# A change to a kernel

A Trainium2 kernel in raw Bass. Each change is traced through the code before it is run; then its result is given, and at the end why.

## The inputs

From the reference program:

~~~python
D_MODEL = 1024
BATCH = 1
SEQ = 512
DEPTH = 2
GRID_W = 64
CTX_LEN = 256
HEAD_DIM = 64
BLOCK = 128
EPS = 1e-6
ROPE_THETA = 10000.0
NEG_INF = -1e30
A_HEADS = 4
A_KV_HEADS = 2
WINDOW = 128
B_HEADS = 4
B_Q_RANK = 192
B_KV_RANK = 128
B_NOPE = 64
B_ROPE = 32
B_V = 64
C_HEADS = 4
C_QK = 32
C_V = 64
D_HEADS = 4
D_KV_HEADS = 2
N_EXPERTS = 16
CAPACITY_FACTOR = 2
D_EXPERT = 1024
A_COLS = A_HEADS * HEAD_DIM + 2 * A_KV_HEADS * HEAD_DIM
B_COLS = B_Q_RANK + B_KV_RANK + B_ROPE
C_COLS = 4 * C_HEADS * C_QK + C_HEADS * C_V
D_COLS = D_HEADS * HEAD_DIM + 2 * D_KV_HEADS * HEAD_DIM
IN_COLS = A_COLS + B_COLS + C_COLS + D_COLS
COL_SPLITS = (A_COLS, A_COLS + B_COLS, A_COLS + B_COLS + C_COLS)
MIX_WIDTH = A_HEADS * HEAD_DIM + B_HEADS * B_V + C_HEADS * C_V + D_HEADS * HEAD_DIM
kernel_name = "hybrid_parallel_heads_diffusion_block"
_drawn_inputs = setup_inputs
def setup_inputs(seed: int = 0) -> dict:
    key = jax.random.key(seed)
    ks = jax.random.split(key, 24)
    D, L = D_MODEL, DEPTH
    def nrm(i, shape, s):
        return jax.random.normal(ks[i], shape, jnp.float32) * s
    def gain(i, shape):
        return 1.0 + nrm(i, shape, 0.02)
    return {
        "x": nrm(0, (BATCH, SEQ, D), 1.0),
        "c": nrm(1, (BATCH, D), 1.0),
        "ctx": nrm(2, (BATCH, CTX_LEN, D), 1.0),
        "c_ctx": nrm(3, (D,), 1.0),
        "w_mod": nrm(4, (L, D, 6 * D), 0.5 * D ** -0.5),
        "b_mod": nrm(5, (L, 6 * D), 0.02),
        "g_attn": gain(6, (L, D)),
        "g_ffn": gain(7, (L, D)),
        "w_in": nrm(8, (L, D, IN_COLS), D ** -0.5),
        "a_sink": nrm(9, (L, A_HEADS), 0.5),
        "b_q_norm": gain(10, (L, B_Q_RANK)),
        "b_w_uq": nrm(11, (L, B_Q_RANK, B_HEADS * (B_NOPE + B_ROPE)), B_Q_RANK ** -0.5),
        "b_kv_norm": gain(12, (L, B_KV_RANK)),
        "b_w_ukv": nrm(13, (L, B_KV_RANK, B_HEADS * (B_NOPE + B_V)), B_KV_RANK ** -0.5),
        "c_lambda": nrm(14, (L, 4, C_QK), 0.1),
        "c_subln": gain(15, (L, C_V)),
        "d_q_norm": gain(16, (L, HEAD_DIM)),
        "d_k_norm": gain(17, (L, HEAD_DIM)),
        "w_out": nrm(18, (L, MIX_WIDTH, D), MIX_WIDTH ** -0.5),
        "w_router": nrm(19, (L, D, N_EXPERTS), D ** -0.5),
        "w_gate": nrm(20, (L, N_EXPERTS, D, D_EXPERT), D ** -0.5),
        "w_up": nrm(21, (L, N_EXPERTS, D, D_EXPERT), D ** -0.5),
        "w_down": nrm(22, (L, N_EXPERTS, D_EXPERT, D), D_EXPERT ** -0.5),
        "g_final": gain(23, (D,)),
    }
def setup_inputs(seed=0):
    import zlib
    import numpy as np
    out = dict(_drawn_inputs(seed))
    spreads = {}
    factors = {'g_attn': 8.0,
     'g_ffn': 5.832,
     'a_sink': 8.0,
     'b_q_norm': 8.0,
     'b_w_uq': 2.691,
     'b_kv_norm': 8.0,
     'c_lambda': 2.997,
     'c_subln': 8.0,
     'd_q_norm': 8.0,
     'd_k_norm': 8.0,
     'g_final': 2.905}
    for name, (base, spread) in spreads.items():
        noise = np.random.default_rng([zlib.crc32(name.encode()), seed]).standard_normal(out[name].shape)
        drawn = base * np.exp(spread * noise) if base else spread * noise
        out[name] = __import__('jax').numpy.asarray(drawn.astype(out[name].dtype))
    for name, factor in factors.items():
        out[name] = (out[name] * factor).astype(out[name].dtype)
    return out
~~~

## The kernel

This version passes the check below. Parts that the changes do not touch are left out, as marked.

~~~python
import math
from contextlib import ExitStack
import concourse.bass as bass
import numpy as np
from concourse import mybir
f32 = mybir.dt.float32
u32 = mybir.dt.uint32
ALU = mybir.AluOpType
ACT = mybir.ActivationFunctionType
AX = mybir.AxisListType
P = 128
D, L = 1024, 2
KD = D // P
CTX, LAT = 256, 512
TC, TL = CTX // P, LAT // P
TT = TC + TL
NTOK = CTX + LAT
EPS = 1e-6
NEG = -1e30
GRID_W = 64
HD = 64
B_NOPE, B_ROPE, B_QR, B_KVR = 64, 32, 192, 128
B_QK = B_NOPE + B_ROPE
C_QK = 32
IN_COLS = 2144
NE, FE = 16, 1024
# ... lines 27 to 34 stand in the diff
SCALE = [HD ** -0.5] * 4 + [B_QK ** -0.5] * 4 + [C_QK ** -0.5] * 8 + [HD ** -0.5] * 4
KTILE = [0] * 4 + [1, 2, 3, 4] + [5] * 4 + [6] * 4 + [7] * 4
LAST_SLOT = [0, 1, 2, 3, 4, 5, 6, 7, 9, 11, 13, 15, 16, 17, 18, 19]
# ... lines 38 to 57 left out
def attention_plan(tiles):
# ... lines 59 to 61 left out
    for s in range(n + LAG + 2):
        v = ready.get(s)
        i, at = divmod(s, SLOTS)
        jobs = []
        if at in QT_AT and i + 1 < len(tiles):
# ... lines 67 to 72 left out
        mult = None
        if v is not None or s >= n:
            mult, waiting = waiting, v
        plan.append((s if s < n else None, v, mult, jobs))
    last = len(tiles) - 1
# ... lines 78 to 84 left out
ACT_DONE = np.cumsum([uses_act(*s) for s in STEPS])
DVE_DONE = np.cumsum([uses_dve(*s) for s in STEPS])
def k_jobs(tau):
    out = []
    if 0 <= tau < NSTEP and SECTIONS[STEPS[tau][0]][0] in ("A", "C1", "D"):
        out.append(tau)
# ... lines 91 to 96 stand in the diff
    out = [("H", f) for f in range(KD)] + [("G", k) for k in range(KD)]
    return out + [("C", (t, h)) for h in range(2) for t in tiles]
def stage_of(st):
# ... lines 100 to 107 left out
def backbone_program(nc, A, out):
    ctx = ExitStack()
    with ctx:
        def sb(name, cols, dt=f32, rows=P):
            return ctx.enter_context(nc.sbuf_tensor(name, [rows, cols], dt))
        def sem(name):
            return ctx.enter_context(nc.semaphore(name))
        def view(tensor, p0, n, col, *dims):
            w = tensor.shape[1]
            return bass.AP(tensor, p0 * w + col, [[w, n], *[list(d) for d in dims]])
        X = sb("X", TT * D)
        ident = sb("ident", P)
        iota = sb("iota", LAT)
        mask = sb("mask", 2 * P)
        modrow = sb("modrow", L * 3 * 512)
        modcol = sb("modcol", L * 96)
        eff = sb("eff", L * 32)
        gtb = sb("gtb", 2 * D)
# ... lines 126 to 128 left out
        gcol = sb("gcol", L * 16)
# ... lines 130 to 133 left out
        wrt = sb("wrt", L * KD * NE)
# ... lines 135 to 137 left out
        scm = sb("scm", KD * 32)
# ... lines 139 to 149 left out
        ar = sb("arena", AR)
        LAMP = 22528
        M_RING = 6144
        FIN, FJ = 4096, 2048
        XN, HT0, WIN, PX = 0, 17664, 23808, 32000
        JUNK, T1, T2, T0 = PX, PX + 1024, PX + 1408, PX + 1792
        T1, T2, T0 = PX + 1024, PX + 1536, PX + 2048
        KN = PX + 2560
        BN = PX + 3328
        KR = PX + 3648
        CQT, CKVT = PX + 3744, PX + 4000
# ... lines 161 to 166 stand in the diff
        SW = (384, 256)
        RSTAGES = (2, 3)
        def places(l):
            at, p = RSTAGES[l] * QUAD * SLOT, {}
            for name, cols in (("XST", KD * SW[l]), ("HID", SW[l] // P * D), ("HIDT", KD * SW[l]), ("XG", SW[l] // P * D),
# ... lines 172 to 175 left out
            at = RSTAGES[l] * QUAD * SLOT
# ... lines 177 to 194 left out
        def bank(b, p0=0, n=P, col=0, w=512):
            t, c = BANKS[b]
            return t[p0:p0 + n, c + col:c + col + w]
        def bankv(b, p0, n, col, *dims):
            t, c = BANKS[b]
            return view(t, p0, n, c + col, *dims)
        s_const, s_x, s_bm = sem("consts_loaded"), sem("tokens_loaded"), sem("bias_loaded")
        s_bm0 = sem("bias_cleared")
        s_mused, s_scm, s_mrow, s_mT, s_mcol = (sem(n) for n in (
            "mod_slots_used", "silu_ready", "mod_row_ready", "mod_transposed", "mod_columns_ready"))
# ... lines 205 to 210 stand in the diff
        s_fin = sem("final_ready")
# ... lines 212 to 218 stand in the diff
            z.update(once)
        s_w = [sem(f"ring_slot{i}") for i in range(12)]
        def slot_filled(l, q, st, e):
# ... lines 222 to 227 left out
        NCONST = 7 + 12 * L
        rows = nc.dram_tensor("normed_rows", (NTOK, D), f32).ap()
        FP = [places(l) for l in range(L)]
        gfin = ar[:, XN:XN + D]
        @block.sync
# ... lines 233 to 238 stand in the diff
            load(iota[:, :], A["iota"], s_const)
            load(mask[:, :], A["mask"], s_const)
            load(rope[:, :], A["rope"], s_const)
            load(sinkn[:, :], A["a_sink"].rearrange("l h -> (l h)").partition_broadcast(P), s_const)
            for l in range(L):
                for h in range(4):
                    load(gD[:, l * 384 + h * 64:l * 384 + h * 64 + 64], A["d_q_norm"][l, :].partition_broadcast(P), s_const)
                for h in range(2):
                    load(gD[:, l * 384 + 256 + h * 64:l * 384 + 320 + h * 64], A["d_k_norm"][l, :].partition_broadcast(P), s_const)
                load(gC[:, l * 64:l * 64 + 64], A["c_subln"][l, :].partition_broadcast(P), s_const)
                load(gcol[:, l * 16:l * 16 + 8], A["g_attn"][l, :].rearrange("(k p) -> p k", p=P), s_const, True)
                load(gcol[:, l * 16 + 8:l * 16 + 16], A["g_ffn"][l, :].rearrange("(k p) -> p k", p=P), s_const, True)
# ... lines 251 to 276 stand in the diff
                    sp.wait_ge(Z[l - 1]["ffn_done"], l)
# ... lines 278 to 288 stand in the diff
                with sp.Fori(0, NQ) as q:
                    for st in range(12):
                        m, hf, kh = stage_of(st)
                        w = A[("w_gate", "w_up", "w_down")[m]][l]
                        sp.wait_ge(z["wused"], q * 12 + (st + 1))
# ... lines 294 to 298 left out
            sp.wait_ge(Z[L - 1]["ffn_done"], L)
            F = FP[L - 1]
            load(gfin, A["g_final"].partition_broadcast(P), s_x)
            for t in range(TL):
# ... lines 303 to 312 stand in the diff
                base = done
                with pool.Fori(0, n) as i:
                    pool.wait_ge(s_pin, i + (base + 1))
                    nc.gpsimd.tensor_tensor(pw[:, 8:16], pw[:, 0:8], pw[:, 16:24], ALU.pow).then_inc(s_pout, 1)
                done += n
            for l in range(L):
                z = Z[l]
                powers(1 + 2 * TT)
                pool.wait_ge(z["proj"], NSTEP)
# ... lines 322 to 324 left out
                pool.wait_ge(s_xd, 16 * (l * TT + len(TILES[l])))
                for q in range(NQ):
                    pool.wait_ge(z["want"], q + 1)
                    for i in range(nx):
                        c = 8 + q if i == 2 else 2 * q + i
                        nc.gpsimd.indirect_dma_start(
                            out=ar[:, F["XG"] + i * D:F["XG"] + (i + 1) * D], out_offset=None, in_=rows,
                            in_offset=bass.IndirectOffsetOnAxis(ap=LIU[:, c:c + 1], axis=0),
                            bounds_check=NTOK - 1).then_inc(z["xg"], 16)
            powers(1)
        @block.tensor
        def _(pe):
            def mm(o, lhsT, rhs, start=True, stop=True):
                return nc.tensor.matmul(o, lhsT, rhs, start=start, stop=stop)
# ... lines 339 to 382 stand in the diff
                        _, _, nq, ncol = SECTIONS[sec]
# ... lines 384 to 398 stand in the diff
                    if 0 <= b < TT:
                        pe.wait_ge(z["bn"], b + 1)
                        if b:
                            pe.wait_ge(z["btev"], b)
# ... lines 403 to 406 left out
                        tr(bank(5, col=256, w=P), ar[:, BN + 192:BN + 320]).then_inc(z["bt"], 1)
                    b = tau - 2
                    if 0 <= b < TT:
                        pe.wait_ge(z["btev"], b + 1)
                        if b:
                            pe.wait_ge(z["bsa"], b)
                            pe.wait_ge(z["bsd"], b)
# ... lines 414 to 420 left out
                        mm(bank(7), ar[:, CKVT:CKVT + P], wukv[:, :]).then_inc(z["bs"], 1)
                    for i in k_jobs(tau - 1):
                        n = K_ORDER.index(i)
                        name = SECTIONS[STEPS[i][0]][0]
                        pe.wait_ge(z["kn"], n + 1)
                        if n >= 2:
                            pe.wait_ge(z["kt"], n - 1)
# ... lines 428 to 434 left out
                        last.then_inc(z["kpe"], 1)
                tiles, mj = TILES[l], 0
                def job(kind, i, r):
# ... lines 438 to 441 left out
                    else:
                        pe.wait_ge(z["bsd"], TT)
                        pe.wait_ge(z["bsa"], TT)
# ... lines 445 to 463 left out
                    mj += 1
                pe.wait_ge(z["kt"], len(K_ORDER))
                pe.wait_ge(z["pact"], int(ACT_DONE[-1]))
# ... lines 467 to 475 stand in the diff
                            pe.wait_ge(z["P"], s - 1)
                        rows = 96 if 4 <= slot < 8 else P
                        qa = QT + i % 2 * SLOTS * P + slot * P
# ... lines 479 to 496 left out
                    if pv is not None:
# ... lines 498 to 502 left out
                        kt = keys_of(tiles[i], LAST_SLOT[u])
                        for n, k in enumerate(kt):
                            a, b = PT + pv % 2 * NTOK + n * P, VV + k * 768 + VCOL[u]
                            last = mm(psO[:, u % 4 * P:(u % 4 + 1) * P], ar[:, a:a + P], ar[:, b:b + P], n == 0, n == len(kt) - 1)
                        last.then_inc(z["O"], 1)
                    for j in jobs:
                        job(*j)
# ... lines 510 to 516 stand in the diff
                    t, g = tl[n // 2], n % 2
                    pe.wait_ge(z["fxn"], n // 2 + 1)
                    if n >= 4:
                        pe.wait_ge(z["fhtev"], n + 1)
                    for c in range(4):
                        a = F["XN2"] + (t - F["t0"]) * D + (4 * g + c) * P
                        last = tr(bank(n % 4, col=c * P, w=P), ar[:, a:a + P])
                    last.then_inc(z["fht"], 1)
                pe.wait_ge(z["fhtev"], 4 + 2 * len(tl))
                streams = [0, 1] if l == 0 else [0]
                for s in streams:
                    c0, n = ((CTX, LAT), (0, CTX))[s]
                    c0 -= F["t0"] * P
                    for k in range(KD):
                        last = mm(bank(s, 0, NE, 0, n), wrt[:, l * P + k * NE:l * P + (k + 1) * NE],
                                  ar[:, F["HT2"] + k * F["n"] + c0:F["HT2"] + k * F["n"] + c0 + n], k == 0, k == KD - 1)
# ... lines 533 to 536 left out
                last.then_inc(z["lt"], 1)
# ... lines 538 to 541 left out
                last.then_inc(z["at"], 1)
                for n in range(2):
                    pe.wait_ge(z["dup"], 2 * l + n + 1)
                    tr(bank(5 + n, 0, P, 0, 48), ar[0:48, F["DUP"] + n * P:F["DUP"] + n * P + P], 48).then_inc(z["dupT"], 1)
# ... lines 546 to 551 left out
                def read(q, n):
                    if JL[n][0] == "G":
                        pe.wait_ge(z["ja"], q * nact + (n - KD + 1 + KD))
# ... lines 555 to 579 left out
                def big(q, st):
                    m, hf, kh = stage_of(st)
                    b0 = 3 * (hf if m == 2 else m)
# ... lines 583 to 607 left out
                pe.wait_ge(z["ja"], KD)
                pe.sem_inc(z["want"], 1)
                def quad(q, final):
# ... lines 611 to 632 left out
                    if not final:
# ... lines 634 to 637 left out
                        pe.sem_inc(z["want"], 1)
# ... lines 639 to 665 left out
                pe.sem_inc(z["ffn_done"], 1)
        @block.scalar
        def _(act):
            def a_(o, i, f=ACT.Copy, **kw):
                return nc.scalar.activation(o, i, f, **kw)
            act.wait_ge(s_const, 16 * NCONST)
            a_(sc[:, :], sc[:, :], ACT.Silu).then_inc(s_silu, 1)
            act.wait_ge(s_lamx, 1)
            for l in range(L):
                a_(lam[:, l * 8 + 2:l * 8 + 4], lam[:, l * 8:l * 8 + 2], ACT.Exp).then_inc(s_lamx, 1)
# ... lines 676 to 699 stand in the diff
                for tau in range(NSTEP + 4):
# ... lines 701 to 707 stand in the diff
                        if name == "B":
                            if t:
                                act.wait_ge(z["bsq"], 2 * t if l == 0 else 2 * t - min(t, TC))
                            if not noq:
                                a_(ar[:, JUNK:JUNK + B_QR], bank(b, w=B_QR), ACT.Square, accum_out=ss[:, 6:7]).then_inc(z["bsq"], 1)
                            a_(ar[:, JUNK + 256:JUNK + 384], bank(b, col=B_QR, w=B_KVR), ACT.Square,
                               accum_out=ss[:, 7:8]).then_inc(z["bsq"], 1)
                            act.wait_ge(z["pdve"], t + 1)
                            act.sem_inc(z["pact"], 1)
                        elif name == "A":
                            last = a_(ar[:, v:v + P], bank(b, col=384, w=P))
                            if t < TC:
                                n = K_ORDER.index(tau)
                                act.wait_ge(z["kpe"], n - 1)
# ... lines 722 to 725 left out
                            last.then_inc(z["pact"], 1)
                            if t < TC:
                                act.wait_ge(z["pact"], int(ACT_DONE[tau]))
                                act.wait_ge(z["kn"], n)
                                act.sem_inc(z["kn"], 1)
                        elif name == "C1":
                            n = K_ORDER.index(tau)
                            act.wait_ge(z["kpe"], n - 1)
                            if not noq:
                                a_(ar[:, QN + t * QNW + QN_AT["C1"]:QN + t * QNW + QN_AT["C1"] + 256], bank(b, w=256))
                            a_(ar[:, KN + n % 2 * 384:KN + n % 2 * 384 + 256], bank(b, col=256, w=256)).then_inc(z["pact"], 1)
                            act.wait_ge(z["pact"], int(ACT_DONE[tau]))
                            act.wait_ge(z["kn"], n)
                            act.sem_inc(z["kn"], 1)
                        elif name == "C2":
                            a_(ar[:, v + 384:v + 640], bank(b, w=256)).then_inc(z["pact"], 1)
                        else:
                            a_(ar[:, v + 640:v + 768], bank(b, col=384, w=P))
                            q0 = 256 if noq else 0
                            if t:
                                act.wait_ge(z["dsq"], 2 * t)
                            a_(ar[:, SQ + q0:SQ + 384], bank(b, col=q0, w=384 - q0), ACT.Square).then_inc(z["dsq"], 1)
                            act.wait_ge(z["dsq"], 2 * t + 1)
                            act.sem_inc(z["pact"], 1)
                    b = tau - 1
                    if 0 <= b < TT:
                        act.wait_ge(z["bt"], b + 1)
                        if b:
                            act.wait_ge(z["bs"], b)
# ... lines 755 to 758 left out
                        a_(ar[:, CKVT:CKVT + P], bank(5, col=256, w=P), ACT.Identity,
                           scale=bgcol[:, l * 3 + 2:l * 3 + 3]).then_inc(z["btev"], 1)
                    b = tau - 2
                    if 0 <= b < TT:
                        n = K_ORDER.index(b)
                        act.wait_ge(z["bs"], b + 1)
                        if n >= 2:
                            act.wait_ge(z["kpe"], n - 1)
                        a_(view(ar, 0, P, KN + n % 2 * 384, (96, 4), (1, 64)), bankv(7, 0, P, 0, (128, 4), (1, 64)))
                        a_(view(ar, 0, P, VV + b * 768 + 128, (64, 4), (1, 64)), bankv(7, 0, P, 64, (128, 4), (1, 64))).then_inc(z["bsa"], 1)
                    for i in k_jobs(tau - 1):
                        n = K_ORDER.index(i)
                        sec, t = STEPS[i]
                        name = SECTIONS[sec][0]
                        kb = 3 + n % 2
                        act.wait_ge(z["kpe"], n + 1)
                        if name == "B":
                            last = a_(view(ar, 0, 96, KT + NTOK + t * P, (NTOK, 4), (1, P)), bankv(kb, 0, 96, 0, (P, 4), (1, P)))
                        elif name == "C1":
                            last = a_(view(ar, 0, P, KT + 5 * NTOK + t * P, (NTOK, 2), (1, P)), bankv(kb, 0, P, 0, (P, 2), (1, P)))
                        else:
                            k0 = KT + (0 if name == "A" else 7) * NTOK + t * P
# ... lines 781 to 786 stand in the diff
                        act.wait_ge(z["T"], v + 1)
                        if v >= 2:
                            act.wait_ge(z["O"], v - 1)
                        w = min(len(keys_of(tiles[i], LAST_SLOT[u])), 4) * P
                        a = PT + v % 2 * NTOK
                        a_(ar[:, a:a + w], psT[:, 0:w]).then_inc(z["PTa"], 1)
# ... lines 793 to 815 left out
                for n in range(4):
                    act.wait_ge(z["fht"], n + 1)
                    a_(gtb[:, n * 512:(n + 1) * 512], bank(n)).then_inc(z["fhtev"], 1)
                for n in range(len(tl) * 2):
                    t, g = tl[n // 2], n % 2
                    act.wait_ge(z["fht"], 4 + n + 1)
# ... lines 822 to 834 left out
                a_(ar[:, F["PRB"] + c0:F["PRB"] + TT * NE], ar[:, F["PRB"] + c0:F["PRB"] + TT * NE], ACT.Exp).then_inc(z["pe_ex"], 1)
# ... lines 836 to 838 left out
                def modulated(x, b):
# ... lines 840 to 845 left out
                    a_(ar[:, a:a + 256], bank(b, w=256), ACT.Identity, scale=eff[:, k:k + 1],
                       bias=modcol[:, m:m + 1]).then_inc(z["ja"], 1)
# ... lines 848 to 856 left out
                with act.Fori(0, NQ - 1) as q:
                    gated(q, 0)
                    gated(q, 1)
                    for x in range(KD):
                        act.wait_ge(z["jp"], q * NJ + (KD + x + 1))
# ... lines 862 to 864 left out
            for t in range(TL):
                act.wait_ge(Z[L - 1]["ffn_done"], L)
                if t:
                    act.wait_ge(s_fin0, t)
                a_(ar[:, FJ:FJ + D], X[:, (TC + t) * D:(TC + t + 1) * D], ACT.Square, accum_out=ss[:, t:t + 1]).then_inc(s_fin0, 1)
        @block.vector
        def _(dve):
# ... lines 872 to 874 left out
            def link(ins):
                chain[0] += 1
                ins.then_inc(s_dve, 1)
                dve.wait_ge(s_dve, chain[0])
            def rsqrt(sums, n, count):
                link(V.tensor_scalar(pw[:, 0:n], sums, 1.0 / count, EPS, ALU.mult, ALU.add))
                powers[0] += 1
                dve.sem_inc(s_pin, 1)
# ... lines 883 to 890 left out
            V.tensor_copy(view(scm, 0, P, 0, (1, 2), (32, KD)), view(sc, 0, P, 0, (KD, 2), (1, KD))).then_inc(s_scm, 1)
# ... lines 892 to 896 left out
            dve.sem_inc(s_lamx, 1)
            dve.wait_ge(s_lamx, 1 + L)
            for l in range(L):
                init = 0.8 - 0.6 * math.exp(-0.3 * l)
                link(V.tensor_tensor(lam[:, l * 8 + 4:l * 8 + 5], lam[:, l * 8 + 3:l * 8 + 4], lam[:, l * 8 + 2:l * 8 + 3], ALU.subtract))
                link(V.tensor_scalar(lam[:, l * 8 + 5:l * 8 + 6], lam[:, l * 8 + 4:l * 8 + 5], -init, None, ALU.add))
# ... lines 903 to 927 stand in the diff
                V.tensor_tensor(view(ar, 0, P, T1, (2 * half, heads), (half, 2), (1, half)),
                                src(0, (2 * half, heads), (half, 2), (1, half)),
                                view(rope, 0, P, c, (0, heads), (0, 2), (1, half)), ALU.mult)
# ... lines 931 to 934 left out
            for l in range(L):
                z = Z[l]
                dve.wait_ge(z["sq"], TT)
                rsqrt(ss[:, 0:TT], TT, D)
# ... lines 939 to 953 stand in the diff
                            dve.wait_ge(z["pact"], int(ACT_DONE[tau]))
                        def src(col, *dims, b=b):
                            return bankv(b, 0, P, col, *dims)
                        if name == "B":
                            dve.wait_ge(z["bsq"], 2 * (t + 1) if l == 0 else 2 * (t + 1) - min(t + 1, TC))
# ... lines 959 to 964 left out
                            if t:
                                dve.wait_ge(z["bt"], t)
# ... lines 967 to 969 left out
                            dve.sem_inc(z["bn"], 1)
# ... lines 971 to 976 left out
                            dve.sem_inc(z["pdve"], 1)
                        else:
# ... lines 979 to 982 left out
                            if name == "D":
                                q0 = 256 if noq else 0
                                hq = q0 // 64
                                dve.wait_ge(z["dsq"], 2 * t + 1)
# ... lines 987 to 989 left out
                                dve.sem_inc(z["dsq"], 1)
# ... lines 991 to 1000 left out
                            if n >= 2:
                                dve.wait_ge(z["kpe"], n - 1)
# ... lines 1003 to 1014 left out
                            dve.sem_inc(z["pdve"], 1)
                            if n:
                                dve.wait_ge(z["kn"], n)
                            dve.sem_inc(z["kn"], 1)
                    b = tau - 2
                    if 0 <= b < TT:
                        n = K_ORDER.index(b)
                        noq = l == L - 1 and b < TC
                        dve.wait_ge(z["bs"], b + 1)
# ... lines 1024 to 1032 left out
                        if n >= 2:
                            dve.wait_ge(z["kpe"], n - 1)
                        link(V.tensor_copy(view(ar, 0, P, KN + n % 2 * 384 + 64, (96, 4), (1, 32)),
                                           view(ar, 0, P, KR + b % 3 * 32, (0, 4), (1, 32))))
                        dve.sem_inc(z["bsd"], 1)
                        dve.wait_ge(z["bsa"], b + 1)
                        if n:
                            dve.wait_ge(z["kn"], n)
                        dve.sem_inc(z["kn"], 1)
                tiles, mj = TILES[l], 0
                dve.wait_ge(z["qz"], l + 1)
                def job(kind, i, r):
# ... lines 1045 to 1064 left out
                    else:
# ... lines 1066 to 1068 left out
                        V.tensor_tensor(X[:, x:x + 512], X[:, x:x + 512], bank(7), ALU.add).then_inc(z["me"], 1)
# ... lines 1070 to 1072 left out
                for s, v, pv, jobs in PLANS[l]:
                    if v is not None and 8 <= v % TURNS < 12:
# ... lines 1075 to 1083 left out
                        V.scalar_tensor_tensor(ar[:, a:a + n], ar[:, b:b + n], kk[:, 0:1], ar[:, a:a + n],
                                               ALU.mult, ALU.add).then_inc(z["mixed"], 1)
                    if s is not None:
                        i, slot = divmod(s, SLOTS)
                        par = i % 2 * SLOTS + slot
                        kt = keys_of(tiles[i], slot)
# ... lines 1090 to 1266 left out
def shape_constants():
    col = np.arange(P)
    before = np.where(col[None, :] >= col[:, None], 0.0, NEG)
    after = np.where(col[None, :] <= col[:, None], 0.0, NEG)
# ... lines 1271 to 1302 left out
~~~

## The check

Each version is built for the chip and then run in the instruction-level simulator with its race detector on. The run must end, and the outputs must be finite and agree with the reference within bounds. A version can fail by a data race, a semaphore race, a deadlock, NaN or inf, wrong values, a read of memory that it has not written, or a refusal by the build. The simulator fills memory that was never written with NaN and refuses most reads of bytes that still belong to an earlier tile.

## Change 1, to the kernel above

~~~diff
--- before.py
+++ after.py
@@ -27,8 +27,8 @@
 CAP_L, CAP_C = 2 * LAT // NE, 2 * CTX // NE
 QUAD = 4
 NQ = NE // QUAD
-SECTIONS = [("B", 512, B_QR, 352), ("A", 0, 256, 512), ("C1", 864, 256, 512),
-            ("C2", 1376, 0, 256), ("D", 1632, 256, 512)]
+SECTIONS = [("B", 512, B_QR, 352), ("A", 0, 256, 512), ("C2", 1376, 0, 256), ("C1", 864, 256, 512),
+            ("D", 1632, 256, 512)]
 STEPS = [(sec, t) for sec in range(len(SECTIONS)) for t in range(TT)]
 NSTEP = len(STEPS)
 SLOTS = 20
@@ -91,6 +91,12 @@
     if 0 <= tau - 2 < TT:
         out.append(tau - 2)
     return out
+MOD_CHUNKS = [(l, r, k) for l in range(L) for r in range(3) for k in range(KD)]
+MOD_AT = {(3 * g + i // 4, 2 * (i % 4) + 1): KD + g * KD + i for g in range(3 * L - 1) for i in range(KD)}
+MOD_STEP = {n: at for at, n in MOD_AT.items()}
+MOD_T_AT = {3 * g + 2: g + 1 for g in range(3 * L - 1)}
+MOD_ADD_AT = {3 * g + 1: g + 1 for g in range(3 * L - 1)}
+MOD_SLOTS = 3
 K_ORDER = [j for tau in range(NSTEP + 3) for j in k_jobs(tau)]
 def jobs_of_quad(with_ctx):
     tiles = list(range(TT)) if with_ctx else list(range(TC, TT))
@@ -161,6 +167,7 @@
         SQ = PX + 4128
         KT, VV, QN = 0, 6144, 10752
         QNW = 1152
+        MS1, MS2 = QN + 640, 5 * NTOK
         QN_AT = {"A": 0, "B": 256, "C1": 640, "D": 896}
         QT, WOUT, PB, PT, OS = 17664, 23808, 32000, 32000 + 3072, 22784
         RING, SLOT = 0, 2048
@@ -205,6 +212,7 @@
         s_silu = sem("silu_done")
         s_dve = sem("dve_chain")
         s_pin, s_pout = sem("pow_base_ready"), sem("pow_done")
+        s_eff = sem("gains_ready")
         s_lamx = sem("lambda_exponents")
         s_fin0 = sem("final_squares")
         s_out = sem("out_stored")
@@ -212,7 +220,7 @@
         s_xd = sem("rows_stored")
         def sems(l, names):
             return {n: sem(f"{n}_{l}") for n in names.split()}
-        Z = [sems(l, "sq xn ht htev gt gtev win0 win1 proj pact pdve dsq bsq bn bt btev bs bsa bsd kn kpe kt "
+        Z = [sems(l, "sq xn ht htev htevd gt gtev win0 win1 proj pact pdve dsq bsq bn bt btev bs bsa bsd kn kpe kt "
                      "S nb P mixed T PTa PTd O Og mj me fxn_sq fxn fht fhtev wused st jp ja jd silu prod y qd xg want gt0") for l in range(L)]
         once = {n: sem(n) for n in "wb wo qz lg lgev lt pe_ex prb at dup dupT ffn_done xready".split()}
         for z in Z:
@@ -233,6 +241,8 @@
         def _(sp):
             def load(dst, src, s, columns=False):
                 sp.dma_start(dst, src, allow_slow_non_contiguous=columns).then_inc(s, 16)
+            load(X[:, 0:TC * D].rearrange("p (t d) -> p t d", t=TC), A["ctx"][0].rearrange("(t p) d -> p t d", p=P), s_x)
+            load(X[:, TC * D:].rearrange("p (t d) -> p t d", t=TL), A["x"][0].rearrange("(t p) d -> p t d", p=P), s_x)
             load(sc[:, 0:KD], A["c"].rearrange("b (k p) -> p (b k)", p=P), s_const, True)
             load(sc[:, KD:2 * KD], A["c_ctx"].rearrange("(k p) -> p k", p=P), s_const, True)
             load(ident[:, :], A["ident"], s_const)
@@ -251,26 +261,31 @@
                 load(bgcol[0:96, l * 3:l * 3 + 2], A["b_q_norm"][l, :].rearrange("(k p) -> p k", p=96), s_const, True)
                 load(bgcol[:, l * 3 + 2:l * 3 + 3], A["b_kv_norm"][l, :].rearrange("(p k) -> p k", k=1), s_const, True)
                 load(ar[:, LAMP + l * 128:LAMP + l * 128 + 128], A["c_lambda"][l].rearrange("a b -> (a b)").partition_broadcast(P), s_const)
+            def mod_chunk(n):
+                l, r, k = MOD_CHUNKS[n]
+                w = A["w_mod"][l, k * P:(k + 1) * P, r * 2048:(r + 1) * 2048]
+                if n < KD:
+                    load(ar[:, M_RING + n * SLOT:M_RING + (n + 1) * SLOT], w, s_w[n])
+                    return
+                i = (n - KD) % MOD_SLOTS
+                if n - KD >= MOD_SLOTS:
+                    sp.wait_ge(s_mused, n - MOD_SLOTS + 1)
+                elif i:
+                    sp.wait_ge(s_mused, KD) if i == 1 else sp.wait_ge(Z[0]["ht"], 2 * TT)
+                if i == 0:
+                    load(gtb[:, :], w, s_w[n % 8])
+                elif i == 1:
+                    load(view(ar, 0, P, MS1, (QNW, 4), (1, 512)), w.rearrange("p (j n) -> p j n", j=4), s_w[n % 8])
+                else:
+                    load(ar[:, MS2:MS2 + SLOT], w, s_w[n % 8])
+            for n in range(KD):
+                mod_chunk(n)
             sp.wait_ge(s_bm0, 1)
             for j in range(4):
                 for s in range(2):
-                    load(view(ar, 32 * j + s, 1, PX, (1536, L), (512, 3), (1, 512)),
+                    load(view(modrow, 32 * j + s, 1, 0, (1536, L), (512, 3), (1, 512)),
                          A["b_mod"].rearrange("l (r j n) -> j l r n", r=3, j=4)[j:j + 1], s_bm)
-            def mod_chunk(n):
-                l, r, k = n // 24, n // 8 % 3, n % 8
-                if n >= 8:
-                    sp.wait_ge(s_mused, n - 7)
-                load(ar[:, M_RING + (n % 8) * SLOT:M_RING + (n % 8 + 1) * SLOT],
-                     A["w_mod"][l, k * P:(k + 1) * P, r * 2048:(r + 1) * 2048], s_w[n % 8])
-            for n in range(8):
-                mod_chunk(n)
-            load(X[:, 0:TC * D].rearrange("p (t d) -> p t d", t=TC), A["ctx"][0].rearrange("(t p) d -> p t d", p=P), s_x)
-            load(X[:, TC * D:].rearrange("p (t d) -> p t d", t=TL), A["x"][0].rearrange("(t p) d -> p t d", p=P), s_x)
-            for l in range(L):
-                load(wrt[:, l * P:(l + 1) * P].rearrange("p (k e) -> p k e", k=KD),
-                     A["w_router"][l].rearrange("(k p) e -> p k e", p=P), s_x)
-            for n in range(8, 48):
-                mod_chunk(n)
+            mod_next = [KD]
             for l in range(L):
                 z = Z[l]
                 if l:
@@ -278,11 +293,22 @@
                 load(wuq[0:96, :].rearrange("p (k n) -> p k n", k=2), A["b_w_uq"][l].rearrange("(k p) n -> p k n", p=96), z["wb"])
                 load(wukv[:, :], A["b_w_ukv"][l], z["wb"])
                 for sec, (_, c0, _, nc_) in enumerate(SECTIONS):
+                    while l == 0 and mod_next[0] < len(MOD_CHUNKS):
+                        n = mod_next[0]
+                        if sec < 2 or (n - MOD_SLOTS >= KD and MOD_STEP[n - MOD_SLOTS][0] >= (sec - 1) * TT):
+                            break
+                        mod_chunk(n)
+                        mod_next[0] += 1
                     if sec >= 2:
                         sp.wait_ge(z["proj"], (sec - 1) * TT)
                     at = WIN + sec % 2 * 4096
                     load(ar[:, at:at + KD * nc_].rearrange("p (k n) -> p k n", k=KD),
                          A["w_in"][l, :, c0:c0 + nc_].rearrange("(k p) n -> p k n", p=P), z[f"win{sec % 2}"])
+                if l == 0:
+                    assert mod_next[0] == len(MOD_CHUNKS)
+                    for k in range(L):
+                        load(wrt[:, k * P:(k + 1) * P].rearrange("p (k e) -> p k e", k=KD),
+                             A["w_router"][k].rearrange("(k p) e -> p k e", p=P), s_x)
                 sp.wait_ge(z["proj"], NSTEP)
                 load(ar[:, WOUT:WOUT + KD * D].rearrange("p (k n) -> p k n", k=KD),
                      A["w_out"][l].rearrange("(k p) n -> p k n", p=P), z["wo"])
@@ -303,10 +329,11 @@
                 sp.wait_ge(s_fin, t + 1)
                 load(out[0, t * P:(t + 1) * P, :], ar[:, FIN + t * D:FIN + (t + 1) * D], s_out)
             sp.wait_ge(s_out, 16 * TL)
+        PBANKS = (2, 3)
         POWS = [1 + 2 * TT + len(TILES[l]) + 1 for l in range(L)]
         @block.gpsimd
         def _(pool):
-            nc.gpsimd.memset(ar[:, PX:PX + L * 1536], 0.0).then_inc(s_bm0, 1)
+            nc.gpsimd.memset(modrow[:, :], 0.0).then_inc(s_bm0, 1)
             done = 0
             def powers(n):
                 nonlocal done
@@ -339,44 +366,49 @@
             def tr(o, in_, n=P):
                 return nc.tensor.transpose(o, in_, ident[0:n, 0:n])
             pe.wait_ge(s_scm, 1)
-            for n in range(48):
-                l, r, k = n // 24, n // 8 % 3, n % 8
+            def mod_mult(n):
                 pe.wait_ge(s_w[n % 8], 16 * (n // 8 + 1))
+                k = n % 8
+                if k == 0 and n:
+                    pe.wait_ge(s_mcol, n // 8)
                 for j in range(4):
-                    a = M_RING + (n % 8) * SLOT + j * 512
-                    last = mm(bank(l * 3 + r, 32 * j, 32), scm[:, k * 32:(k + 1) * 32], ar[:, a:a + 512], k == 0, k == 7)
+                    if n < KD:
+                        rhs = ar[:, M_RING + n * SLOT + j * 512:M_RING + n * SLOT + (j + 1) * 512]
+                    else:
+                        i = (n - KD) % MOD_SLOTS
+                        t, a = ((gtb, j * 512), (ar, MS1 + j * QNW), (ar, MS2 + j * 512))[i]
+                        rhs = t[:, a:a + 512]
+                    last = mm(bank(2, 32 * j, 32), scm[:, k * 32:(k + 1) * 32], rhs, k == 0, k == 7)
                 last.then_inc(s_mused, 1)
-            for n in range(6):
-                pe.wait_ge(s_mrow, n + 1)
-                if n >= 2:
-                    pe.wait_ge(s_mcol, n - 1)
+            def mod_transpose(g):
+                pe.wait_ge(s_mrow, g + 1)
                 for t in range(4):
-                    last = tr(bank(6 + n % 2, col=t * P, w=P), modrow[:, n * 512 + t * P:n * 512 + (t + 1) * P])
+                    last = tr(bank(2, col=t * P, w=P), modrow[:, g * 512 + t * P:g * 512 + (t + 1) * P])
                 last.then_inc(s_mT, 1)
+            for n in range(KD):
+                mod_mult(n)
             for l in range(L):
                 z = Z[l]
-                def gates(sec, got, sent, b0, before=()):
+                def gates(sec, sent, banks):
                     for n in range(4):
                         s, jj = n // 2, n % 2
-                        for w in before:
-                            w()
                         j = 2 * (sec % 2) + jj
-                        mm(bank(b0 + n), view(ident, 0, P, 32 * j + s, (0, P)),
+                        mm(bank(banks[n]), view(ident, 0, P, 32 * j + s, (0, P)),
                            modrow[:, l * 1536 + sec // 2 * 512:l * 1536 + sec // 2 * 512 + 512]).then_inc(z[sent], 1)
-                if l == 0:
-                    pe.wait_ge(s_mcol, 6)
-                gates(2, "gtev", "gt", 4)
                 for n in range(TT * 2):
                     t, g = n // 2, n % 2
+                    if l == 0 and n == 4:
+                        mod_transpose(0)
                     pe.wait_ge(z["xn"], t + 1)
                     if n >= 4:
-                        pe.wait_ge(z["htev"], n - 3)
+                        pe.wait_ge(z["htev" if g == 0 else "htevd"], t - 1)
                     for c in range(4):
                         a = XN + t * D + (4 * g + c) * P
-                        last = tr(bank(n % 4, col=c * P, w=P), ar[:, a:a + P])
+                        last = tr(bank(4 + n % 4, col=c * P, w=P), ar[:, a:a + P])
                     last.then_inc(z["ht"], 1)
-                pe.wait_ge(z["htev"], TT * 2)
-                pe.wait_ge(z["gtev"], 4)
+                pe.wait_ge(z["htev"], TT)
+                pe.wait_ge(z["htevd"], TT)
+                NB = PBANKS[l]
                 for tau in range(NSTEP + 4):
                     if tau < NSTEP:
                         sec, t = STEPS[tau]
@@ -384,15 +416,19 @@
                         skip = nq if (l == L - 1 and t < TC) else 0
                         if t == 0:
                             pe.wait_ge(z[f"win{sec % 2}"], 16 * (sec // 2 + 1))
-                        if tau >= 3:
-                            if ACT_DONE[tau - 3]:
-                                pe.wait_ge(z["pact"], int(ACT_DONE[tau - 3]))
-                            if DVE_DONE[tau - 3]:
-                                pe.wait_ge(z["pdve"], int(DVE_DONE[tau - 3]))
+                        if tau >= NB:
+                            if ACT_DONE[tau - NB]:
+                                pe.wait_ge(z["pact"], int(ACT_DONE[tau - NB]))
+                            if DVE_DONE[tau - NB]:
+                                pe.wait_ge(z["pdve"], int(DVE_DONE[tau - NB]))
                         for k in range(KD):
                             a = WIN + sec % 2 * 4096 + k * ncol
                             h = HT0 + k * NTOK + t * P
-                            last = mm(bank(tau % 3, col=skip, w=ncol - skip), ar[:, h:h + P], ar[:, a + skip:a + ncol],
+                            if l == 0 and (tau, k) in MOD_AT:
+                                mod_mult(MOD_AT[tau, k])
+                            if l == 0 and k == 4 and tau in MOD_T_AT:
+                                mod_transpose(MOD_T_AT[tau])
+                            last = mm(bank(tau % NB, col=skip, w=ncol - skip), ar[:, h:h + P], ar[:, a + skip:a + ncol],
                                       k == 0, k == KD - 1)
                         last.then_inc(z["proj"], 1)
                     b = tau - 1
@@ -467,9 +503,12 @@
                 pe.wait_ge(z["pdve"], int(DVE_DONE[-1]))
                 for r in range(3):
                     job("Q", 0, r)
+                gates(2, "gt", (4, 5, 6, 3))
                 for s, v, pv, jobs in PLANS[l]:
                     if s is not None:
                         i, slot = divmod(s, SLOTS)
+                        if s == 1:
+                            pe.wait_ge(z["gtev"], 4)
                         if slot == 0:
                             pe.wait_ge(z["me"], 3 if i == 0 else 7 * i - 1)
                         if s >= 2:
@@ -510,7 +549,7 @@
                 pe.wait_ge(z["me"], mj)
                 pe.sem_inc(z["wused"], RSTAGES[l])
                 F = FP[l]
-                gates(5, "", "fht", 0)
+                gates(5, "fht", (0, 1, 2, 3))
                 pe.wait_ge(z["fhtev"], 4)
                 tl = TILES[l]
                 for n in range(len(tl) * 2):
@@ -676,24 +715,21 @@
             for l in range(L):
                 z = Z[l]
                 if l == 0:
-                    act.wait_ge(s_x, 16 * 4)
+                    act.wait_ge(s_x, 16 * 2)
                 else:
                     act.wait_ge(Z[l - 1]["ffn_done"], l)
-                act.wait_ge(s_mrow, 6)
                 for t in range(TT):
                     if t:
                         act.wait_ge(z["sq"], t)
                     a_(ar[:, JUNK:JUNK + D], X[:, t * D:(t + 1) * D], ACT.Square, accum_out=ss[:, t:t + 1]).then_inc(z["sq"], 1)
-                for n in range(TT * 2):
-                    t, g = n // 2, n % 2
-                    if n == 0:
-                        act.wait_ge(s_mcol, 7)
-                    act.wait_ge(z["ht"], n + 1)
+                for t in range(TT):
+                    if t == 0:
+                        act.wait_ge(s_eff, 1 + l)
+                    act.wait_ge(z["ht"], 2 * t + 1)
                     s = 0 if t >= TC else 1
-                    for c in range(4):
-                        k = 4 * g + c
+                    for k in range(4):
                         h = HT0 + k * NTOK + t * P
-                        last = a_(ar[:, h:h + P], bank(n % 4, col=c * P, w=P), ACT.Identity,
+                        last = a_(ar[:, h:h + P], bank(4 + 2 * (t % 2), col=k * P, w=P), ACT.Identity,
                                   scale=eff[:, l * 32 + s * 8 + k:l * 32 + s * 8 + k + 1],
                                   bias=modcol[:, l * 96 + s * 8 + k:l * 96 + s * 8 + k + 1])
                     last.then_inc(z["htev"], 1)
@@ -701,7 +737,7 @@
                     if tau < NSTEP and uses_act(*STEPS[tau]):
                         sec, t = STEPS[tau]
                         name = SECTIONS[sec][0]
-                        b = tau % 3
+                        b = tau % PBANKS[l]
                         noq = l == L - 1 and t < TC
                         act.wait_ge(z["proj"], tau + 1)
                         v = VV + t * 768
@@ -781,6 +817,9 @@
                             last = a_(ar[:, k0:k0 + P], bank(kb, w=P))
                         last.then_inc(z["kt"], 1)
                 tiles = TILES[l]
+                for n, b in enumerate((4, 5, 6, 3)):
+                    act.wait_ge(z["gt"], n + 1)
+                    a_(gtb[:, n * 512:(n + 1) * 512], bank(b)).then_inc(z["gtev"], 1)
                 for s, v, pv, jobs in PLANS[l]:
                     if v is not None:
                         i, u = divmod(v, TURNS)
@@ -903,25 +942,26 @@
                 link(V.tensor_scalar(gC[:, l * 64:l * 64 + 64], gC[:, l * 64:l * 64 + 64], 1 - init, None, ALU.mult))
                 link(V.tensor_copy(view(sink, 0, P, l * 8, (2, 2), (1, 2)), view(sinkn, 0, P, l * 4, (1, 2), (2, 2))))
                 link(V.tensor_scalar(sink[:, l * 8 + 4:l * 8 + 8], sink[:, l * 8:l * 8 + 4], -1.0, None, ALU.mult))
-            dve.wait_ge(s_bm, 16 * 8)
-            for n in range(6):
-                dve.wait_ge(s_mused, 8 * (n + 1))
-                V.tensor_tensor(modrow[:, n * 512:(n + 1) * 512], bank(n), ar[:, PX + n * 512:PX + (n + 1) * 512],
+            def mod_rows(g):
+                dve.wait_ge(s_bm, 16 * 8)
+                dve.wait_ge(s_mused, KD * (g + 1))
+                V.tensor_tensor(modrow[:, g * 512:(g + 1) * 512], modrow[:, g * 512:(g + 1) * 512], bank(2),
                                 ALU.add).then_inc(s_mrow, 1)
-            for n in range(6):
-                l, r = n // 3, n % 3
-                dve.wait_ge(s_mT, n + 1)
+            def mod_columns(g):
+                l, r = divmod(g, 3)
+                dve.wait_ge(s_mT, g + 1)
                 for s in range(2):
                     last = V.tensor_copy(view(modcol, 0, P, l * 96 + 2 * r * 16 + s * 8, (16, 2), (4, 2), (1, 4)),
-                                         bankv(6 + n % 2, 0, P, s, (64, 2), (32, 2), (P, 4)))
+                                         bankv(2, 0, P, s, (64, 2), (32, 2), (P, 4)))
                 last.then_inc(s_mcol, 1)
-            dve.wait_ge(s_mcol, 6)
-            for l in range(L):
-                for f in range(2):
-                    last = V.scalar_tensor_tensor(view(eff, 0, P, l * 32 + f * 16, (8, 2), (1, 8)),
-                                                  view(modcol, 0, P, l * 96 + (1 + 3 * f) * 16, (8, 2), (1, 8)), 1.0,
-                                                  view(gcol, 0, P, l * 16 + f * 8, (0, 2), (1, 8)), ALU.add, ALU.mult)
-            last.then_inc(s_mcol, 1)
+                if r != 1:
+                    f = r // 2
+                    dve.wait_ge(s_mcol, g + 1)
+                    link(V.scalar_tensor_tensor(view(eff, 0, P, l * 32 + f * 16, (8, 2), (1, 8)),
+                                                view(modcol, 0, P, l * 96 + (1 + 3 * f) * 16, (8, 2), (1, 8)), 1.0,
+                                                view(gcol, 0, P, l * 16 + f * 8, (0, 2), (1, 8)), ALU.add, ALU.mult))
+                    if f == 0:
+                        dve.sem_inc(s_eff, 1)
             def rot(src, srcw, half, heads, lt):
                 c = lt * 48 + (0 if half == 32 else 32)
                 w = TL * 48
@@ -939,15 +979,28 @@
                 for t in range(TT):
                     V.tensor_scalar(ar[:, XN + t * D:XN + (t + 1) * D], X[:, t * D:(t + 1) * D], pwr[:, t:t + 1], None,
                                     ALU.mult).then_inc(z["xn"], 1)
-                for n in range(4):
-                    dve.wait_ge(z["gt"], n + 1)
-                    V.tensor_copy(gtb[:, n * 512:(n + 1) * 512], bank(4 + n)).then_inc(z["gtev"], 1)
+                if l == 0:
+                    mod_rows(0)
+                    mod_columns(0)
+                for t in range(TT):
+                    dve.wait_ge(z["ht"], 2 * t + 2)
+                    s = 0 if t >= TC else 1
+                    for k in range(4, 8):
+                        h = HT0 + k * NTOK + t * P
+                        last = V.tensor_scalar(ar[:, h:h + P], bank(5 + 2 * (t % 2), col=(k - 4) * P, w=P),
+                                               eff[:, l * 32 + s * 8 + k:l * 32 + s * 8 + k + 1],
+                                               modcol[:, l * 96 + s * 8 + k:l * 96 + s * 8 + k + 1], ALU.mult, ALU.add)
+                    last.then_inc(z["htevd"], 1)
                 dve.wait_ge(z["ht"], 2 * TT)
                 for tau in range(NSTEP + 4):
+                    if l == 0 and tau in MOD_ADD_AT:
+                        mod_rows(MOD_ADD_AT[tau])
+                    if l == 0 and tau in MOD_T_AT:
+                        mod_columns(MOD_T_AT[tau])
                     if tau < NSTEP and uses_dve(*STEPS[tau]):
                         sec, t = STEPS[tau]
                         name = SECTIONS[sec][0]
-                        b, lt = tau % 3, t - TC
+                        b, lt = tau % PBANKS[l], t - TC
                         noq = l == L - 1 and t < TC
                         dve.wait_ge(z["proj"], tau + 1)
                         if name == "A":
~~~

### Trace

1. The hunks, in order.
- `SECTIONS`: C2 now comes before C1. Steps: B 0-5, A 6-11, C2 12-17, C1 18-23, D 24-29.
- New tables `MOD_CHUNKS`, `MOD_AT`, `MOD_STEP`, `MOD_T_AT`, `MOD_ADD_AT`, `MOD_SLOTS = 3`.
- `MS1 = 11392`, `MS2 = 3840`: staging areas inside QN and KT.
- New semaphores `s_eff`, `htevd`.
- Sync: X is loaded first; `b_mod` goes into `modrow`; chunks 8-47 go into `gtb`, MS1, MS2; `wrt` loads move late, still on `s_x`.
- `PBANKS = (2, 3)`; Pool clears `modrow`.
- PE: modulation uses bank 2; HT transposes use banks 4-7; `gates(2, ...)` moves behind the Q jobs, banks 4, 5, 6, 3.
- ACT: `s_x` wait is 32; evacuates k 0-3; copies gates into `gtb`.
- DVE: `mod_rows`, `mod_columns`, evacuates k 4-7.

2. Chunk schedule. `MOD_AT` puts n = 8+8g+i at step 3g+i//4, g = 0..4: chunks 8-15 at steps 0-1, chunks 40-47 at steps 12-13. Group g+1 is added at step 3g+1 and transposed at 3g+2, the last at step 14. On sync, sec 0 and 1 break at once. At sec 2 the loop stops when `MOD_STEP[n-3][0] >= 6`; chunk 24 is at step 6, so chunks 8-26 go out. At sec 3 the bound is 12, chunk 40, so 27-42 go out. At sec 4 the bound is 18, so 43-47 go out and the assert holds.

3. Does sync deadlock with PE? The wait for chunk n is `s_mused >= n-2`, meaning chunk n-3 is consumed, which is the previous user of the slot. Chunk 26 needs chunk 23, step 4, section B, already loaded. Chunk 27 is needed at step 6, after `proj >= 6` releases sync. Chunk 42 needs chunk 39, step 10. Chunk 43 is needed at step 12 and needs chunk 40, also step 12, whose `win0` load precedes it. No cycle. Each `s_w[n % 8]` has one DMA in flight, as chunk n-8 was consumed before chunk n-3.

4. First fills of the staging slots. MS1 covers columns 11392-11904, 12544-13056, 13696-14208, 14848-15360, inside the first ring (6144-22528); `sp.wait_ge(s_mused, KD)` orders it. MS2 (3840-5888) lies in XN (0-6144); `Z[0]["ht"] >= 12` orders it after the transposes. `gtb` has no earlier user.

5. Do the staging areas meet live data? MS1 is the C1 field of QN tiles 0-3, MS2 is KT tile 5, and both are written only for C1, at step 18 or later. The last chunk is read at step 13, and ACT waits `proj >= tau+1` first. `gtb` is next written after `gt`, later still on PE. The section swap makes this hold.

6. Bank 2, group to group. `mod_mult` at k == 0 waits `s_mcol >= n//8`, after both copies of the previous group. `mod_rows` waits `s_mused`, `mod_transpose` waits `s_mrow`, `mod_columns` waits `s_mT`. On DVE `mod_rows(g+1)` at the top of step 3g+1 needs chunk 15+8g at k = 7 of that step; PE there needs `pdve` of step 3g-1 only, already issued. `mod_columns` at 3g+2 needs the transpose at k = 4, which needs `pdve` of step 3g. Layer 0 projections use banks 0, 1 on all three engines, so their accumulation groups do not share bank 2. The first group: `mod_rows(0)` follows the `xn` writes, PE does `mod_transpose(0)` at n = 4 before waiting `htev >= 1`, and ACT gets `s_eff` from `mod_columns(0)`. That chain resolves.

7. First ring against HT0. Chunks 5-7 reach 16384-22528, over HT0 (17664 on). HT writes follow `s_eff` or `mod_columns(0)`, both after `s_mused >= 8`. LAMP starts at 22528, also inside HT0; the linked DVE lambda work precedes `mod_columns(0)`, so its reads are finished.

8. HT banks. PE writes bank 4+n%4: g = 0 gives 4+2(t%2), g = 1 gives 5+2(t%2), matching ACT and DVE. For n = 4 (t = 2, g = 0) the wait `htev >= 1` frees tile 0's bank 4; for n = 11 `htevd >= 4` frees tile 3's bank 7. ACT and DVE never share a bank. `tensor_scalar` has one PSUM input and two fp32 SBUF pointer scalars, which is legal. DVE's read of `eff` and `modcol` follows the `link` in `mod_columns(0)`. `s_eff` rises at g = 0 and g = 3, matching `1 + l`. The f = 1 gains are linked at g = 2 and 5, long before the FFN stage.

9. `s_x` for ACT. `act.wait_ge(s_x, 16 * 2)` must mean ctx and x landed. The `wrt` loads on `s_x` are issued after `sp.wait_ge(z["proj"], 18)`, which depends on ACT's squares, so they cannot fill the count of 32. This wait is sound.

10. Who orders the `wrt` loads before the router matmul? Before the change ACT's `s_x >= 64` covered all four loads at the start, and everything PE did afterwards descended from it. That wait is now 32, and the printed diff adds no wait for 64. The PE lines ahead of `mm(bank(s, 0, NE, 0, n), wrt[...])` are printed: `fhtev >= 4`, `fxn`, `fhtev`, none on `s_x`. Sync issues `wrt`, waits `proj >= 30`, issues `w_out` on `wo`. The Trainium skill, "DMA: Bandwidth & Descriptors", states that completion is not FIFO per issuing engine and that only a DMA's own full semaphore count is the ordering a kernel has. So a wait on `wo` is not a wait on `wrt`'s own count. Lines left out could hold an `s_x` wait, but an unchanged one for 64 cannot be seen; DVE's first reads of X come through `sq`, and the wait for `gfin` comes after the router. The printed lines show no wait on `s_x` between the DMA write of `wrt` and PE's read at layer 0. In time the load lands a whole attention phase earlier, so values would be right; if nothing else orders the pair, the detector is what reports it.

11. Moved gates. They follow the three Q jobs and write banks 4, 5, 6, 3. PE has waited `kt >= len(K_ORDER)` (banks 3, 4), `btev` (bank 5), and earlier in `job` `bsd`, `bsa`. Which banks the Q jobs and score steps use is left out. The wait `gtev >= 4` stands at s == 1, so step 0 must use none of the four banks; that cannot be tested from the printed lines. In layer 1, `gtb` is overwritten after `ffn_done` of layer 0 through ACT's own wait.

12. Weighing. Chunk ring, bank 2, HT evacuation and semaphore counts all close. The likely fault is step 10: the router weights lost their printed wait for 64. The gate banks of step 11 are an untested earlier risk of the same kind. The forecast is a data race on `wrt`.

Verdict before the run: it fails with a data race (chance of passing: 27 in 100).

### Result

The version failed with a semaphore race.

~~~text
SemaphoreRace: PE (I-691) waits for semaphore $232 ring_slot0 >= 16, which can be met by SP (I-85) (incremented it to 16) and also by SP (I-106) (incremented it to 32): on hardware the wait may pass after either.
~~~

## Trying a fix

PE's wait for `ring_slot0 >= 16` is the one before chunk 0 in `mod_mult`. SP I-85 is chunk 0's load; I-106 is chunk 8's, also on `s_w[0]`. From I-85, eight chunks, the `s_bm0` wait, eight `b_mod` loads, `wuq`, `wukv` and two `w_in` loads lead to 106. The new `mod_chunk` waits from chunk 11 on, and for `i` 1 or 2; chunk 8 has `i == 0` and no wait, where the old code had `s_mused >= 1`. Step 3's chain through chunk n-3 starts only at chunk 11. The repair orders chunk 8 after PE's wait, and `s_mused >= 1` suffices; chunks 9 and 10 already wait behind all eight. The same kind of slip, a lost wait, stands at `wrt` (step 10), so PE waits for `s_x >= 64`.

~~~diff
--- before.py
+++ after.py
@@ -271,5 +271,7 @@
                 if n - KD >= MOD_SLOTS:
                     sp.wait_ge(s_mused, n - MOD_SLOTS + 1)
-                elif i:
+                elif i == 0:
+                    sp.wait_ge(s_mused, 1)
+                else:
                     sp.wait_ge(s_mused, KD) if i == 1 else sp.wait_ge(Z[0]["ht"], 2 * TT)
                 if i == 0:
@@ -563,4 +565,5 @@
                     last.then_inc(z["fht"], 1)
                 pe.wait_ge(z["fhtev"], 4 + 2 * len(tl))
+                pe.wait_ge(s_x, 16 * 4)
                 streams = [0, 1] if l == 0 else [0]
                 for s in streams:
~~~

Chunk 8's increment now follows PE's first wait and matmul, and chunk 0 needs nothing from SP behind the new wait, so no cycle forms. The count 64 on `s_x` is ctx, x and two `wrt` loads; `gfin` follows the last `ffn_done`, after both PE waits. The main remaining risk is the moved gates in banks 4, 5, 6 and 3 against left-out Q jobs and score steps, or another fault hidden behind the first. Chance of passing: 76 in 100.

The patched version passed the check.

The run confirms that the two waits together pass the check (not run on a chip). `sp.wait_ge(s_mused, 1)` cures the reported fault and holds chunk 8's load back only until chunk 0's matmuls have finished. The `s_x` wait was not run alone, so the run proves no race on `wrt`; at layer 1 it is already met. A separate semaphore for the `gtb` loads, with PE's waits and counts changed to match, would be another place to mend (not run).

## Why change 1 failed

For a wait for at least a count on a semaphore that DMAs raise, an increment that it did not count must be ordered after the wait or after the counted increments. The Trainium skill, "DMA: Bandwidth & Descriptors", states that a later DMA in flight on the same semaphore can fill the count. On a chip PE could therefore read chunk 0 partly stale (not run). The earlier `if n >= 8: sp.wait_ge(s_mused, n - 7)` protected this.

The trace in hindsight. Step 3 went wrong: "Each `s_w[n % 8]` has one DMA in flight, as chunk n-8 was consumed before chunk n-3." Chunks 8, 9 and 10 take other branches than the one that waits for chunk n-3. Chunk 9 waits `s_mused >= 8` and chunk 10 waits `ht >= 12`, both after all of chunks 0-7 are consumed; chunk 8 has no such wait.

Step 4 visited these first fills but closed with "`gtb` has no earlier user", checking the buffer and not the semaphore. Running `elif i:` with i = 0, or listing the removed `sp.wait_ge(s_mused, n - 7)`, would have shown it.

Step 10's `wrt` finding agrees with the wait that the patched version adds, but no run reported a race on `wrt` or tested that wait alone. Step 12 ranked it first wrongly: PE meets the `ring_slot0` wait at its first `mod_mult`, long before the router. Its "Chunk ring, bank 2, HT evacuation and semaphore counts all close" repeats the error of step 3.

Step 5 also names too little. Each 512-column block of MS1 covers the C1 and the D field of a QN tile, and the 2048 columns of MS2 cover KT tiles 5 and 6 and part of tile 7, which is D's. D runs from step 24, so the conclusion of step 5 stands.

To carry over. When a DMA ring's buffers are re-indexed while its completion semaphores keep the old index, run the first trips of every branch and check that each load is issued only after the consumer has passed its wait for the previous load on that semaphore, or after that previous load's full count has arrived. A fresh destination buffer does not make the semaphore free.
